# A change to a kernel

A Trainium2 kernel in Tile. Each change is traced through the code before it is run; then its result is given, and at the end why.

## The inputs

From the reference program:

~~~python
D_MODEL = 1024
BATCH = 1
SEQ = 1024
DEPTH = 2
N_A = max(1, DEPTH // 2)
N_B = DEPTH - N_A
D_RNN = 1280
RNN_BLOCKS = 10
RNN_BW = D_RNN // RNN_BLOCKS
CONV_WIDTH = 4
LRU_C = 8.0
N_HEADS = 8
QK_NOPE = 128
QK_ROPE = 64
V_DIM = 128
KV_RANK = 256
Q_RANK = 384
ROPE_THETA = 10000.0
Q_BLOCK = 128
ATTN_SCALE = (QK_NOPE + QK_ROPE) ** -0.5
EPS = 1e-6
kernel_name = "yoco_rglru_mla_hybrid"
_drawn_inputs = setup_inputs
def setup_inputs(seed: int = 0) -> dict:
    key = jax.random.key(seed)
    ks = jax.random.split(key, 24)
    f32 = jnp.float32
    nrm = lambda k, shape, fan_in: jax.random.normal(k, shape, f32) * (fan_in ** -0.5)
    gain = lambda k, shape: 1.0 + 0.02 * jax.random.normal(k, shape, f32)
    small = lambda k, shape: 0.01 * jax.random.normal(k, shape, f32)
    u = jax.random.uniform(ks[8], (N_A, D_RNN), f32, 0.9, 0.999)
    a0 = u ** (1.0 / LRU_C)
    lam = jnp.log(a0) - jnp.log1p(-a0)
    return {
        "x": jax.random.normal(ks[0], (BATCH, SEQ, D_MODEL), f32),
        "norm_a": gain(ks[1], (N_A, D_MODEL)),
        "w_in_a": nrm(ks[2], (N_A, D_MODEL, 2 * D_RNN), D_MODEL),
        "conv_w": nrm(ks[3], (N_A, CONV_WIDTH, D_RNN), CONV_WIDTH),
        "conv_b": small(ks[4], (N_A, D_RNN)),
        "w_rg": nrm(ks[5], (N_A, RNN_BLOCKS, RNN_BW, RNN_BW), RNN_BW),
        "b_rg": small(ks[6], (N_A, D_RNN)),
        "w_ig": nrm(ks[7], (N_A, RNN_BLOCKS, RNN_BW, RNN_BW), RNN_BW),
        "b_ig": small(ks[9], (N_A, D_RNN)),
        "lru_lambda": lam,
        "w_out_a": nrm(ks[10], (N_A, D_RNN, D_MODEL), D_RNN),
        "norm_kv": gain(ks[11], (D_MODEL,)),
        "w_dkv": nrm(ks[12], (D_MODEL, KV_RANK + QK_ROPE), D_MODEL),
        "kv_norm": gain(ks[13], (KV_RANK,)),
        "w_uk": nrm(ks[14], (KV_RANK, N_HEADS, QK_NOPE), KV_RANK),
        "w_uv": nrm(ks[15], (KV_RANK, N_HEADS, V_DIM), KV_RANK),
        "norm_b": gain(ks[16], (N_B, D_MODEL)),
        "w_in_b": nrm(ks[17], (N_B, D_MODEL, Q_RANK + N_HEADS * V_DIM), D_MODEL),
        "q_norm": gain(ks[18], (N_B, Q_RANK)),
        "w_uq": nrm(ks[19], (N_B, Q_RANK, N_HEADS, QK_NOPE + QK_ROPE), Q_RANK),
        "w_out_b": nrm(ks[20], (N_B, N_HEADS * V_DIM, D_MODEL), N_HEADS * V_DIM),
        "final_norm": gain(ks[21], (D_MODEL,)),
    }
def setup_inputs(seed=0):
    import zlib
    import numpy as np
    out = dict(_drawn_inputs(seed))
    spreads = {}
    factors = {'norm_a': 5.453,
     'b_rg': 8.0,
     'b_ig': 8.0,
     'norm_kv': 8.0,
     'kv_norm': 8.0,
     'norm_b': 8.0,
     'q_norm': 8.0,
     'final_norm': 2.748}
    for name, (base, spread) in spreads.items():
        noise = np.random.default_rng([zlib.crc32(name.encode()), seed]).standard_normal(out[name].shape)
        drawn = base * np.exp(spread * noise) if base else spread * noise
        out[name] = __import__('jax').numpy.asarray(drawn.astype(out[name].dtype))
    for name, factor in factors.items():
        out[name] = (out[name] * factor).astype(out[name].dtype)
    return out
~~~

## The kernel

This version passes the check below.

~~~python
from contextlib import ExitStack
import numpy as np
import concourse.bass as bass
import concourse.tile as tile
from concourse import mybir
from concourse.masks import make_identity
F32 = mybir.dt.float32
F32R = mybir.dt.float32r
AF = mybir.ActivationFunctionType
ALU = mybir.AluOpType
AX = mybir.AxisListType
PSUM = bass.MemoryType.PSUM
DRAM = bass.MemoryType.DRAM
S = 1024
D = 1024
NKT = 8
NCT = 10
NH = 8
EPS = 1e-6
SCALE = 192 ** -0.5
NEG = -1e30
P = 128
NPAGES = 36
NSPILL = 6
WPRI = 100
GSIG = 0
WOUT_AT = (0, 2, 4)
DPART = ((0, 0, 2), (0, 2, 4), (0, 4, 6), (1, 0, 2), (1, 2, 4), (1, 4, 6))
PEORD = 0
TLS = 0
DEPQ = "gpsimd"
LOOK = 2
KQ_AT = (0, 1, 1, 1, 0, 1, 0, 0)
V0_AT = (1, 1, 1, 1, 0)
V_AT = (0, 0, 0, 0, 0, 0, 1, 1)
D_AT = (0, 1, 1, 1, 1, 1, 1, 1)
PVD = 1
VQB = 4
TF = 2
HW = 512
_E = mybir.EngineType
SPN = (14, 5)
PG1 = 1
CHUNKS = ((0, 512), (512, 256), (768, 256))
FINAL = ((0, 2, "vector", "sync"), (6, 8, "gpsimd", "scalar"), (2, 4, "vector", "sync"), (4, 6, "vector", "sync"))
GADD = (1, 3)
MAN0 = "SAD"
NA, CW, CB, BR, BI, LAM, NKV, KVN, NB, QN, FN, NVEC = 0, 8, 48, 58, 68, 78, 88, 96, 98, 106, 109, 117
def trunk(tc, xT, wina, vecs, wgate, wouta, winc, wuk, wuv, wuq, wuqr, woutb, rope, outT, dbg=None):
    nc = tc.nc
    V, A, T, G = nc.vector, nc.scalar, nc.tensor, nc.gpsimd
    dbg = dbg or {}
    DQ = getattr(nc, DEPQ)
    es = ExitStack()
    if PEORD:
        es.enter_context(tc.manual_schedule(engines={mybir.EngineType.PE}))
    con = es.enter_context(tc.tile_pool(name="con", bufs=1))
    pgs = es.enter_context(tc.tile_pool(name="pgs", bufs=NPAGES))
    wp = es.enter_context(tc.tile_pool(name="wp", bufs=4))
    dp = es.enter_context(tc.tile_pool(name="dp", bufs=1, space=DRAM))
    uid = [0]
    def nm(s):
        uid[0] += 1
        return f"{s}_{uid[0]}"
    def page(dt=F32R):
        return pgs.tile([P, S], dt, tag="pg", name=nm("pg"))
    def f(ap):
        return ap.bitcast(F32)
    def hl(src, hi, lo):
        A.activation(out=hi, in_=src, func=AF.Copy)
        V.tensor_tensor(out=lo, in0=src, in1=f(hi), op=ALU.subtract)
    def wload(src, n, gain=None, tag="w", pool=wp, rb=2, hb=4, pri=True, cast=False):
        with tc.high_priority(offset=WPRI if pri else 0):
            raw = pool.tile([P, n], F32, tag=tag + "r", bufs=rb, name=nm("wr"))
            hi = pool.tile([P, n], F32R, tag=tag + "h", bufs=hb, name=nm("wh"))
            lo = pool.tile([P, n], F32R, tag=tag + "l", bufs=hb, name=nm("wl"))
            nc.sync.dma_start(out=raw, in_=src)
            if gain is not None:
                k = n // P
                r3 = raw.rearrange("p (k m) -> p k m", m=P)
                V.tensor_tensor(out=r3, in0=r3, in1=gain.unsqueeze(2).to_broadcast([P, k, P]), op=ALU.mult)
            if cast:
                G.dma_start(out=hi, in_=src)
                V.tensor_tensor(out=lo, in0=raw, in1=f(hi), op=ALU.subtract)
            else:
                hl(raw, hi, lo)
        return hi, lo
    def wtile(src, nk, gain=None, step=4, cast=False):
        ks = []
        for k0 in range(0, nk, step):
            k1 = min(nk, k0 + step)
            hi, lo = wload(src[:, k0 * P:k1 * P], (k1 - k0) * P, None if gain is None else gain[:, k0:k1], cast=cast)
            for k in range(k1 - k0):
                ks.append((hi[:, k * P:(k + 1) * P], lo[:, k * P:(k + 1) * P]))
        return ks
    def mm3(ps, w, r, first, last):
        T.matmul(out=ps, lhsT=w[0], rhs=r[0], start=first, stop=False)
        T.matmul(out=ps, lhsT=w[0], rhs=r[1], start=False, stop=False)
        T.matmul(out=ps, lhsT=w[1], rhs=r[0], start=False, stop=last)
    def mmt(ps, ws, rs, sl, first=True, last=True):
        n = len(ws)
        for k in range(n):
            mm3(ps, ws[k], (rs[k][0][:, sl], rs[k][1][:, sl]), first and k == 0, last and k == n - 1)
    def hs(h):
        return slice(h * HW, (h + 1) * HW)
    vec = con.tile([P, NVEC], F32, name="vec")
    nc.sync.dma_start(out=vec, in_=vecs)
    tiny = con.tile([P, 1], F32, name="tiny")
    V.memset(tiny, 1e-30)
    atab = con.tile([P, 1], F32, name="atab")
    onesd = con.tile([P, P], F32, name="onesd")
    V.memset(onesd, 1.0)
    onesr = con.tile([P, P], F32R, name="onesr")
    V.tensor_copy(out=onesr, in_=onesd)
    def rstd(acc_half, out, ps, inv, y, u, parts=None):
        if parts is None:
            T.matmul(out=ps, lhsT=onesd, rhs=acc_half, start=True, stop=True)
        else:
            hl(acc_half, *parts)
            T.matmul(out=ps, lhsT=onesr, rhs=parts[0], start=True, stop=False)
            T.matmul(out=ps, lhsT=onesr, rhs=parts[1], start=False, stop=True)
        newton(out, ps, inv, y, u)
    def newton(out, ps, inv, y, u):
        A.activation(out=y, in_=ps, func=AF.Abs_reciprocal_sqrt, scale=inv)
        V.tensor_tensor(out=u, in0=y, in1=y, op=ALU.mult)
        V.scalar_tensor_tensor(out=u, in0=ps, scalar=inv, in1=u, op0=ALU.mult, op1=ALU.mult)
        V.scalar_tensor_tensor(out=out, in0=u, scalar=-3.0, in1=y, op0=ALU.add, op1=ALU.mult)
    def sumsq(acc, sq, first, n):
        if first:
            V.scalar_tensor_tensor(out=acc, in0=acc, scalar=EPS * n / P, in1=sq, op0=ALU.add, op1=ALU.add)
        else:
            V.tensor_tensor(out=acc, in0=acc, in1=sq, op=ALU.add)
    def byr(out, src, r):
        V.scalar_tensor_tensor(out=out, in0=src, scalar=-0.5, in1=r, op0=ALU.mult, op1=ALU.mult)
    ident = con.tile([P, P], F32, name="ident")
    make_identity(nc, ident)
    mask = con.tile([P, P], F32, name="mask")
    G.memset(mask, 0.0)
    G.affine_select(out=mask, in_=mask, compare_op=ALU.is_ge, fill=NEG, base=0, pattern=[[-1, P]], channel_multiplier=1)
    pr_ = ExitStack()
    rbp = pr_.enter_context(tc.tile_pool(name="rbp", bufs=1))
    pa = ExitStack()
    ta = pa.enter_context(tc.tile_pool(name="ta", bufs=2))
    pp = ExitStack()
    psp = pp.enter_context(tc.tile_pool(name="psp", bufs=8, space=PSUM))
    def tt(dt=F32):
        return ta.tile([P, HW], dt, tag="t", bufs=14, name=nm("t"))
    def pst():
        return psp.tile([P, HW], F32, tag="ps", name=nm("ps"))
    spc = con.tile([P, 2, NCT], F32, name="spc")
    lam = vec[:, LAM:LAM + NCT]
    def softplus():
        tl_ = [con.tile([P, NCT], F32, name=f"sp{i}") for i in range(5)]
        ti = con.tile([P, NCT], mybir.dt.int32, name="spi")
        y, n, fr, p_, q = tl_
        V.tensor_scalar(out=y, in0=lam, scalar1=-1.0, scalar2=None, op0=ALU.mult)
        yield
        V.tensor_tensor(out=y, in0=y, in1=lam, op=ALU.min)
        yield
        V.tensor_scalar(out=y, in0=y, scalar1=-87.0, scalar2=None, op0=ALU.max)
        yield
        V.tensor_scalar(out=n, in0=y, scalar1=1.4426950408889634, scalar2=None, op0=ALU.mult)
        yield
        V.tensor_copy(out=ti, in_=n)
        yield
        V.tensor_copy(out=n, in_=ti)
        yield
        V.scalar_tensor_tensor(out=fr, in0=n, scalar=-0.693359375, in1=y, op0=ALU.mult, op1=ALU.add)
        yield
        V.scalar_tensor_tensor(out=fr, in0=n, scalar=2.12194440e-4, in1=fr, op0=ALU.mult, op1=ALU.add)
        yield
        c = 1.0
        cs = []
        for k in range(1, 13):
            c /= k
            cs.append(c)
        V.tensor_scalar(out=p_, in0=fr, scalar1=cs[-1], scalar2=None, op0=ALU.mult)
        yield
        for k in range(len(cs) - 2, -1, -1):
            V.scalar_tensor_tensor(out=p_, in0=p_, scalar=cs[k], in1=fr, op0=ALU.add, op1=ALU.mult)
            yield
        V.tensor_scalar(out=n, in0=n, scalar1=127.0, scalar2=8388608.0, op0=ALU.add, op1=ALU.mult)
        yield
        V.tensor_copy(out=ti, in_=n)
        yield
        V.scalar_tensor_tensor(out=y, in0=p_, scalar=1.0, in1=ti.bitcast(F32), op0=ALU.add, op1=ALU.mult)
        yield
        V.tensor_scalar(out=n, in0=y, scalar1=2.0, scalar2=None, op0=ALU.add)
        yield
        V.reciprocal(out=fr, in_=n)
        yield
        V.tensor_tensor(out=fr, in0=fr, in1=y, op=ALU.mult)
        yield
        V.tensor_tensor(out=q, in0=fr, in1=fr, op=ALU.mult)
        yield
        V.tensor_scalar(out=p_, in0=q, scalar1=1.0 / 19, scalar2=None, op0=ALU.mult)
        yield
        for k in (17, 15, 13, 11, 9, 7, 5, 3):
            V.scalar_tensor_tensor(out=p_, in0=p_, scalar=1.0 / k, in1=q, op0=ALU.add, op1=ALU.mult)
            yield
        V.scalar_tensor_tensor(out=p_, in0=p_, scalar=1.0, in1=fr, op0=ALU.add, op1=ALU.mult)
        yield
        V.tensor_scalar(out=n, in0=lam, scalar1=-1.0, scalar2=0.0, op0=ALU.mult, op1=ALU.max)
        yield
        V.scalar_tensor_tensor(out=n, in0=p_, scalar=2.0, in1=n, op0=ALU.mult, op1=ALU.add)
        yield
        for i, s in enumerate((-8.0, 8.0)):
            V.tensor_scalar(out=spc[:, i, :], in0=n, scalar1=s, scalar2=None, op0=ALU.mult)
            yield
    accp = rbp.tile([P, S], F32, tag="rb", bufs=1, name="accp")
    wx, wg, xs, xrs = [], [], [], []
    def xload(k):
        xr = page(F32)
        nc.sync.dma_start(out=xr, in_=xT[:, k, :])
        xrs.append(xr)
    def xsplit(k):
        g = vec[:, NA + k:NA + k + 1]
        xh, xl = page(), page()
        A.activation(out=xh, in_=xrs[k], func=AF.Copy, scale=g)
        V.scalar_tensor_tensor(out=xl, in0=xrs[k], scalar=g, in1=f(xh), op0=ALU.mult, op1=ALU.subtract)
        xs.append((xh, xl))
    def wraw(src, k0):
        raw = wp.tile([P, 4 * P], F32, tag="wr", bufs=2, name=nm("wr"))
        nc.sync.dma_start(out=raw, in_=src[:, k0 * P:(k0 + 4) * P])
        return raw
    def wsplit(raw, ks):
        hi = wp.tile([P, 4 * P], F32R, tag="wh", bufs=4, name=nm("wh"))
        lo = wp.tile([P, 4 * P], F32R, tag="wl", bufs=4, name=nm("wl"))
        hl(raw, hi, lo)
        ks += [(hi[:, k * P:(k + 1) * P], lo[:, k * P:(k + 1) * P]) for k in range(4)]
    def squares(k):
        if k == 0:
            A.activation(out=accp, in_=xrs[k], func=AF.Square)
        else:
            A.activation(out=xrs[k], in_=xrs[k], func=AF.Square)
            if k in GADD:
                G.tensor_tensor(out=accp, in0=accp, in1=xrs[k], op=ALU.add)
            else:
                sumsq(accp, xrs[k], k == 7, D)
    warm = pst()
    for i in range(14):
        T.matmul(out=warm[:, 0:P], lhsT=onesd, rhs=onesd, start=True, stop=True)
    rb = accp
    with tc.manual_schedule(engines={dict(S=_E.SP, A=_E.Activation, D=_E.DVE, P=_E.PE, G=_E.Pool)[c] for c in MAN0}):
        A.activation(out=atab, in_=onesd[:, 0:1], func=AF.Abs_reciprocal_sqrt)
        sp = softplus()
        def step(n):
            for _ in range(n):
                next(sp, None)
        xload(0)
        r = [wraw(wina[0], 0)]
        r.append(wraw(wina[NCT], 0))
        xload(1)
        xload(2)
        xload(3)
        step(SPN[0])
        xsplit(0)
        wsplit(r[0], wx)
        wsplit(r[1], wg)
        r = [wraw(wina[0], 4), wraw(wina[NCT], 4)]
        for k in range(4, NKT):
            xload(k)
        xsplit(1)
        step(SPN[1])
        squares(0)
        xsplit(2)
        step(SPN[1])
        squares(1)
        xsplit(3)
        step(SPN[1])
        wsplit(r[0], wx)
        wsplit(r[1], wg)
        step(SPN[1])
        for k in range(4, NKT):
            xsplit(k)
            step(SPN[1])
            squares(k - 2)
            step(SPN[1])
        ws = wload(wgate[0], 2 * P, tag="s", pool=ta, rb=1, hb=1)
        squares(6)
        squares(7)
        step(99)
        ps0 = [pst() for _ in range(4)]
        for k in range(NKT):
            for i in range(4):
                mm3(ps0[i], (wx, wg)[i // 2][k], (xs[k][0][:, hs(i % 2)], xs[k][1][:, hs(i % 2)]), k == 0, k == NKT - 1)
        for h in range(2):
            t1, t2 = tt(), tt()
            rstd(accp[:, hs(h)], rb[:, hs(h)], pst(), 1.0 / D, t1, t2)
    ys = []
    def conv(ct, ps):
        cwv = [vec[:, CW + NCT * j + ct:CW + NCT * j + ct + 1] for j in range(4)]
        cbv = vec[:, CB + ct:CB + ct + 1]
        xcs = []
        xb_prev = None
        for h in range(2):
            xb = ta.tile([P, 3 + HW], F32, tag="xb", name=nm("xb"))
            if h == 0:
                V.memset(xb[:, 0:3], 0.0)
            else:
                V.tensor_copy(out=xb[:, 0:3], in_=xb_prev[:, HW:HW + 3])
            byr(xb[:, 3:], ps[h], rb[:, hs(h)])
            xb_prev = xb
            xc = tt()
            A.activation(out=xc, in_=xb[:, 3:], func=AF.Identity, scale=cwv[3], bias=cbv)
            for j in (2, 1, 0):
                V.scalar_tensor_tensor(out=xc, in0=xb[:, j:j + HW], scalar=cwv[j], in1=xc, op0=ALU.mult, op1=ALU.add)
            xch = tt(F32R)
            xcl = tt(F32R)
            hl(xc, xch, xcl)
            xcs.append((xc, xch, xcl))
        return xcs
    def gates_a(ct, wg, pgs_):
        gt = page(F32)
        for h in range(2):
            if pgs_ is None:
                pg = pst()
                mmt(pg, wg, xs, hs(h))
            else:
                pg = pgs_[h]
            gf = gt[:, hs(h)]
            byr(gf, pg, rb[:, hs(h)])
            if GSIG:
                sg = tt()
                A.activation(out=sg, in_=gf, func=AF.Sigmoid)
                V.tensor_tensor(out=gf, in0=gf, in1=sg, op=ALU.mult)
            else:
                A.activation(out=gf, in_=gf, func=AF.Silu)
        return gt
    def rgig(ct, ws, xcs):
        rgh, rgl = ws
        st = []
        for h in range(2):
            xc, xch, xcl = xcs[h]
            pr, pi = pst(), pst()
            mm3(pr, (rgh[:, 0:P], rgl[:, 0:P]), (xch, xcl), True, True)
            mm3(pi, (rgh[:, P:], rgl[:, P:]), (xch, xcl), True, True)
            thr, thi = tt(), tt()
            A.activation(out=thr, in_=pr, func=AF.Sigmoid, bias=vec[:, BR + ct:BR + ct + 1])
            A.activation(out=thi, in_=pi, func=AF.Sigmoid, bias=vec[:, BI + ct:BI + ct + 1])
            V.tensor_tensor(out=xc, in0=xc, in1=thi, op=ALU.mult)
            st.append((xc, thr))
        return st
    def tail(ct, st, gt):
        av = []
        for h in range(2):
            xc, thr = st[h]
            th, a_ = tt(), tt()
            A.activation(out=th, in_=thr, func=AF.Tanh, scale=spc[:, 1, ct:ct + 1])
            A.activation(out=a_, in_=thr, func=AF.Exp, scale=spc[:, 0, ct:ct + 1])
            A.activation(out=thr, in_=a_, func=AF.Square)
            V.scalar_tensor_tensor(out=thr, in0=thr, scalar=1.0, in1=th, op0=ALU.add, op1=ALU.mult)
            av.append(a_)
        yh, yl = page(), page()
        for h in range(2):
            b_, thr = st[h]
            A.activation(out=thr, in_=thr, func=AF.Sqrt, bias=tiny)
            V.tensor_tensor(out=b_, in0=b_, in1=thr, op=ALU.mult)
            V.tensor_tensor_scan(out=b_, data0=av[h], data1=b_, initial=0.0 if h == 0 else st[0][0][:, HW - 1:HW],
                                 op0=ALU.mult, op1=ALU.add)
            gf = gt[:, hs(h)]
            V.tensor_tensor(out=gf, in0=gf, in1=b_, op=ALU.mult)
            hl(gf, yh[:, hs(h)], yl[:, hs(h)])
        ys.append((yh, yl))
    prev = None
    for ct in range(NCT):
        ps = ps0[:2] if ct == 0 else psn
        pg1 = pg1 if ct == 1 else None
        if ct:
            ws = wload(wgate[ct], 2 * P, tag="s", pool=ta, rb=1, hb=1, cast=True)
        if ct + 1 < NCT:
            wx = wtile(wina[ct + 1], NKT, cast=True)
        else:
            wo = wtile(wouta[0], NCT)
        xcs = conv(ct, ps)
        gt = gates_a(ct, wg, (ps0[2:], pg1, None)[min(ct, 2)])
        if prev is not None:
            tail(*prev)
        if ct + 1 < NCT:
            wg = wtile(wina[NCT + ct + 1], NKT, cast=True)
            psn = [pst(), pst()]
            for h in range(2):
                mmt(psn[h], wx, xs, hs(h))
            if ct == 0:
                pg1 = [pst(), pst()]
                for h in range(PG1):
                    mmt(pg1[h], wg, xs, hs(h))
            prev = (ct, rgig(ct, ws, xcs), gt)
            if ct == 0:
                for h in range(PG1, 2):
                    mmt(pg1[h], wg, xs, hs(h))
    pso = [pst(), pst()]
    for h in range(2):
        mmt(pso[h], wo[:8], ys, hs(h), last=False)
    tail(ct, rgig(ct, ws, xcs), gt)
    if 'y' in dbg:
        for ct in range(NCT):
            nc.sync.dma_start(out=dbg['y'][ct, 0], in_=f(ys[ct][0]))
            nc.sync.dma_start(out=dbg['y'][ct, 1], in_=f(ys[ct][1]))
    gkv, gb = vec[:, NKV:NKV + NKT], vec[:, NB:NB + NKT]
    order = [(winc[m], NKT, gkv if m < 3 else gb) for m in range(6 + NH)]
    wq_ = []
    def wnext():
        if order:
            wq_.append(wtile(*order.pop(0)))
        return wq_.pop(0)
    x1d = dp.tile([NKT, P, S], F32, name="x1d")
    xs1 = [(page(), page()) for _ in range(NKT)]
    acc1 = rbp.tile([P, S], F32, tag="rb", bufs=1, name="acc1")
    def out_a(dt, h, po):
        xr = ta.tile([P, HW], F32, tag="xb", name=nm("xr"))
        nc.sync.dma_start(out=xr, in_=xT[:, dt, hs(h)])
        x1 = tt()
        V.tensor_tensor(out=x1, in0=po, in1=xr, op=ALU.add)
        hl(x1, xs1[dt][0][:, hs(h)], xs1[dt][1][:, hs(h)])
        DQ.dma_start(out=x1d[dt, :, hs(h)], in_=x1)
        if dt == 0:
            A.activation(out=acc1[:, hs(h)], in_=x1, func=AF.Square)
        else:
            sq = tt()
            A.activation(out=sq, in_=x1, func=AF.Square)
            sumsq(acc1[:, hs(h)], sq, dt == 1, D)
    w1 = wtile(wouta[1], NCT)
    ps1 = [pst(), pst()]
    for h in range(2):
        mmt(ps1[h], w1[:8], ys, hs(h), last=False)
    for dt, w, pp_ in ((0, wo, pso), (1, w1, ps1)):
        for h in range(2):
            mmt(pp_[h], w[8:], ys[8:], hs(h), first=False)
            out_a(dt, h, pp_[h])
    for dt in range(2, NKT):
        w = wtile(wouta[dt], NCT)
        if dt + 1 == NKT:
            wq_.append(wtile(*order.pop(0)))
        for h in range(2):
            po = pst()
            mmt(po, w, ys, hs(h))
            out_a(dt, h, po)
    if 'x1' in dbg:
        for k in range(NKT):
            nc.sync.dma_start(out=dbg['x1'][k, 0], in_=f(xs1[k][0]))
            nc.sync.dma_start(out=dbg['x1'][k, 1], in_=f(xs1[k][1]))
    pa.close()
    pc = ExitStack()
    tcp = pc.enter_context(tc.tile_pool(name="tcp", bufs=2, reuse_waits="tile"))
    cs = tcp.tile([P, S], F32, name="cs", bufs=1)
    sn = tcp.tile([P, S], F32, name="sn", bufs=1)
    nc.sync.dma_start(out=cs, in_=rope[0])
    nc.sync.dma_start(out=sn, in_=rope[1])
    def parts2():
        return [tcp.tile([P, HW], F32R, tag=t, name=nm(t)) for t in ("th", "tl")]
    def lowrank(n):
        return ([(page(), page()) for _ in range(n)], [page(F32) for _ in range(n)],
                [tcp.tile([P, HW], F32, tag=f"acc{h}", name=nm("acc"), bufs=1) for h in range(2)])
    def raw_in(st, j, h, ps):
        _, ts, acc = st
        t = ts[j][:, hs(h)]
        byr(t, ps, r1[:, hs(h)])
        if j == 0:
            A.activation(out=acc[h], in_=t, func=AF.Square)
        else:
            sq = tcp.tile([P, HW], F32, tag="t1", name=nm("sq"))
            A.activation(out=sq, in_=t, func=AF.Square)
            sumsq(acc[h], sq, j == 1, P * len(ts))
    def normed(st, gcol, fac):
        out, ts, acc = st
        n = len(ts)
        gs = tcp.tile([P, n], F32, tag="gs", name=nm("gs"))
        V.tensor_scalar(out=gs, in0=vec[:, gcol:gcol + n], scalar1=-0.5 * fac, scalar2=None, op0=ALU.mult)
        for h in range(2):
            t1 = tcp.tile([P, HW], F32, tag="t1", name=nm("t1"))
            t2 = tcp.tile([P, HW], F32, tag="t2", name=nm("t2"))
            rstd(acc[h], acc[h], pst(), 1.0 / (P * n), t1, t2, parts2())
            for j in range(n):
                t = ts[j][:, hs(h)]
                V.scalar_tensor_tensor(out=t, in0=t, scalar=gs[:, j:j + 1], in1=acc[h], op0=ALU.mult, op1=ALU.mult)
                hl(t, out[j][0][:, hs(h)], out[j][1][:, hs(h)])
        return out
    r1 = acc1
    skv = lowrank(2)
    pk = [[pst(), pst()] for _ in range(2)]
    for j in range(2):
        w = wnext()
        if j == 0:
            for h in range(2):
                mmt(pk[j][h], w[:7], xs1, hs(h), last=False)
            for h in range(2):
                mmt(pk[j][h], w[7:], xs1[7:], hs(h), first=False)
        else:
            for h in range(2):
                mmt(pk[j][h], w, xs1, hs(h))
    for h in range(2):
        t1 = tcp.tile([P, HW], F32, tag="t1", name=nm("t1"))
        t2 = tcp.tile([P, HW], F32, tag="t2", name=nm("t2"))
        rstd(acc1[:, hs(h)], r1[:, hs(h)], pst(), 1.0 / D, t1, t2, parts2())
    for j in range(2):
        for h in range(2):
            raw_in(skv, j, h, pk[j][h])
    sgn = con.tile([P, 1], F32, name="sgn")
    for j in range(4):
        V.memset(sgn[32 * j:32 * j + 32, :], -1.0 if j % 2 == 0 else 1.0)
    w = wnext()
    R1, R2 = page(), page()
    for h in range(2):
        ps = pst()
        mmt(ps, w, xs1, hs(h))
        ta_ = tcp.tile([P, HW], F32, tag="ka", name=nm("ka"))
        tb_ = tcp.tile([P, HW], F32, tag="kb", name=nm("kb"))
        byr(ta_, ps, r1[:, hs(h)])
        for j in range(4):
            i = j ^ 1
            DQ.dma_start(out=tb_[32 * j:32 * j + 32, :], in_=ta_[32 * i:32 * i + 32, :])
        V.tensor_tensor(out=ta_, in0=ta_, in1=cs[:, hs(h)], op=ALU.mult)
        V.scalar_tensor_tensor(out=tb_, in0=tb_, scalar=sgn, in1=sn[:, hs(h)], op0=ALU.mult, op1=ALU.mult)
        V.tensor_tensor(out=ta_, in0=ta_, in1=tb_, op=ALU.add)
        hl(ta_, R1[:, hs(h)], R2[:, hs(h)])
    ckv = normed(skv, KVN, 1.0)
    sq_ = lowrank(3)
    for j in range(3):
        w = wnext()
        for h in range(2):
            ps = pst()
            mmt(ps, w, xs1, hs(h))
            raw_in(sq_, j, h, ps)
    gd = dp.tile([NH, P, S], F32, name="gd")
    def gate_b(j):
        w = wnext()
        gt = page(F32)
        for h in range(2):
            ps = pst()
            mmt(ps, w, xs1, hs(h))
            g = gt[:, hs(h)]
            byr(g, ps, r1[:, hs(h)])
            t = tcp.tile([P, HW], F32, tag="t1", name=nm("tg"))
            A.activation(out=t, in_=g, func=AF.Sigmoid)
            V.tensor_tensor(out=g, in0=g, in1=t, op=ALU.mult)
        DQ.dma_start(out=gd[j], in_=gt)
    gate_b(0)
    cq = normed(sq_, QN, SCALE)
    gate_b(1)
    qsd = dp.tile([4, 2 * P, S], F32, name="qsd")
    for g in range(2):
        wa, wb = wtile(wuqr[2 * g], 3), wtile(wuqr[2 * g + 1], 3)
        for h in range(2):
            pA, pB = pst(), pst()
            mmt(pA, wa, cq, hs(h))
            mmt(pB, wb, cq, hs(h))
            for c, (o1, o2, op) in enumerate(((cs, sn, ALU.subtract), (sn, cs, ALU.add))):
                t1 = tcp.tile([P, HW], F32, tag="t1", name=nm("t1"))
                t2 = tcp.tile([P, HW], F32, tag="t2", name=nm("t2"))
                V.tensor_tensor(out=t1, in0=pA, in1=o1[:, hs(h)], op=ALU.mult)
                V.tensor_tensor(out=t2, in0=pB, in1=o2[:, hs(h)], op=ALU.mult)
                V.tensor_tensor(out=t1, in0=t1, in1=t2, op=op)
                th = tcp.tile([P, HW], F32R, tag="th", name=nm("th"))
                tl = tcp.tile([P, HW], F32R, tag="tl", name=nm("tl"))
                hl(t1, th, tl)
                DQ.dma_start(out=qsd[c, g * P:(g + 1) * P, hs(h)], in_=f(th))
                DQ.dma_start(out=qsd[2 + c, g * P:(g + 1) * P, hs(h)], in_=f(tl))
    for j in range(2, NH):
        gate_b(j)
    pc.close()
    pr_.close()
    pp.close()
    pt = ExitStack()
    tp = pt.enter_context(tc.tile_pool(name="tp", bufs=2, reuse_waits="tile"))
    pss = es.enter_context(tc.tile_pool(name="pss", bufs=2, space=PSUM, reuse_waits="tile"))
    def pm():
        return pss.tile([P, HW], F32, tag="pm", bufs=4, name=nm("pm"))
    vt = {}
    def kq(hd):
        wk, wq = wtile(wuk[hd], 2), wtile(wuq[hd], 3)
        k, q = (page(), page()), (page(), page())
        qs = tp.tile([P, S], F32R, tag="qs", name=nm("qs"))
        for c in range(4):
            nc.sync.dma_start(out=f(qs[32 * c:32 * c + 32, :]), in_=qsd[c, 32 * hd:32 * hd + 32, :])
        def proj(w, src, dst, h):
            ps = pm()
            mmt(ps, w, src, hs(h))
            hl(ps, dst[0][:, hs(h)], dst[1][:, hs(h)])
        work = [lambda a=a, h=h: proj(*a, h) for a in ((wq, cq, q), (wk, ckv, k)) for h in range(2)]
        return (k, q, qs), work
    def vals(pair, half):
        if half == 0:
            vt[pair] = []
        uh, ul = wload(wuv[pair], 512)
        t = (page(), page())
        vt[pair].append(t)
        def piece(sp):
            ps = pm()
            for sb in range(2):
                o = ps[:, sb * 256:(sb + 1) * 256]
                c0 = (half * 4 + sp * 2 + sb) * P
                for kt in range(2):
                    ch, cl = ckv[kt][0][:, c0:c0 + P], ckv[kt][1][:, c0:c0 + P]
                    u = slice(kt * 256, (kt + 1) * 256)
                    T.matmul(out=o, lhsT=ch, rhs=uh[:, u], start=kt == 0, stop=False)
                    T.matmul(out=o, lhsT=ch, rhs=ul[:, u], start=False, stop=False)
                    T.matmul(out=o, lhsT=cl, rhs=uh[:, u], start=False, stop=kt == 1)
            hl(ps, t[0][:, hs(sp)], t[1][:, hs(sp)])
        return [lambda sp=sp: piece(sp) for sp in range(2)]
    def scores(hd, qb, k, q, qs):
        nk = (qb + 1) * P
        ps = pss.tile([P, S], F32, tag="s", name=nm("s"))
        ql = slice(qb * P, nk)
        o = P if nk == 5 * P else 0
        sc = ps[:, o:o + nk]
        for c0, c1 in ((0, min(nk, HW - o)), (HW - o, nk)):
            if c0 >= c1:
                continue
            c = slice(c0, c1)
            T.matmul(out=sc[:, c], lhsT=q[0][:, ql], rhs=k[0][:, c], start=True, stop=False)
            T.matmul(out=sc[:, c], lhsT=q[0][:, ql], rhs=k[1][:, c], start=False, stop=False)
            T.matmul(out=sc[:, c], lhsT=q[1][:, ql], rhs=k[0][:, c], start=False, stop=False)
            T.matmul(out=sc[:, c], lhsT=qs[:, ql], rhs=R1[:, c], start=False, stop=False)
            T.matmul(out=sc[:, c], lhsT=qs[:, ql], rhs=R2[:, c], start=False, stop=True)
        V.tensor_tensor(out=sc[:, ql], in0=sc[:, ql], in1=mask, op=ALU.add)
        m = tp.tile([P, 1], F32, tag="m", bufs=4, name=nm("m"))
        V.tensor_reduce(out=m, in_=sc, axis=AX.X, op=ALU.max, negate=True)
        p_ = page(F32)
        l = tp.tile([P, 1], F32, tag="l", bufs=4, name=nm("l"))
        A.activation(out=p_[:, 0:nk], in_=sc, func=AF.Exp, bias=m, accum_out=l)
        V.reciprocal(out=l, in_=l)
        V.tensor_scalar(out=p_[:, 0:nk], in0=p_[:, 0:nk], scalar1=l, scalar2=None, op0=ALU.mult)
        return p_
    def transposes(qb, p_, pts):
        for b0 in range(0, qb + 1, 4):
            b1 = min(qb + 1, b0 + 4)
            ps = pm()
            for b in range(b0, b1):
                T.transpose(out=ps[:, (b - b0) * P:(b - b0 + 1) * P], in_=p_[:, b * P:(b + 1) * P], identity=ident)
            th, tl = pts[b0 // 4]
            c = (qb % 4) * P
            src = ps[:, 0:(b1 - b0) * P].rearrange("p (k q) -> p k q", q=P)
            hl(src, th[:, 0:b1 - b0, c:c + P], tl[:, 0:b1 - b0, c:c + P])
    def pv(hd, g, pts):
        ps = pm()
        v = vt[hd // 2]
        nb = 4 * (g + 1)
        for b in range(nb):
            c = slice(max(0, b - 4 * g) * P, HW)
            vs = slice((b % 4) * 256 + (hd % 2) * P, (b % 4) * 256 + (hd % 2) * P + P)
            vh, vl = v[b // 4][0][:, vs], v[b // 4][1][:, vs]
            th, tl = pts[b // 4][0][:, b % 4, c], pts[b // 4][1][:, b % 4, c]
            T.matmul(out=ps[:, c], lhsT=vh, rhs=th, start=b == 0, stop=False)
            T.matmul(out=ps[:, c], lhsT=vh, rhs=tl, start=False, stop=False)
            T.matmul(out=ps[:, c], lhsT=vl, rhs=th, start=False, stop=b == nb - 1)
        y = gates[hd][:, hs(g)]
        V.tensor_tensor(out=y, in0=ps, in1=y, op=ALU.mult)
        if g == 0:
            ysb[hd] = (page(), page())
        hl(y, ysb[hd][0][:, hs(g)], ysb[hd][1][:, hs(g)])
        if hd < NSPILL and g == 1:
            for i in range(2):
                DQ.dma_start(out=ysd[hd, i], in_=f(ysb[hd][i]))
    gates = []
    ysb = [None] * NH
    ysd = dp.tile([NSPILL, 2, P, S], F32, name="ysd")
    def yload(hd):
        ysb[hd] = (page(), page())
        for i in range(2):
            nc.sync.dma_start(out=f(ysb[hd][i]), in_=ysd[hd, i])
    wob = []
    def wout(dt):
        w = (page(), page())
        for c in range(2):
            raw = wp.tile([P, HW], F32, tag="wr", bufs=2, name=nm("wr"))
            nc.sync.dma_start(out=raw, in_=woutb[dt, :, hs(c)])
            if c == 0:
                G.dma_start(out=w[0], in_=woutb[dt])
            V.tensor_tensor(out=w[1][:, hs(c)], in0=raw, in1=f(w[0][:, hs(c)]), op=ALU.subtract)
        wob.append([(w[0][:, k * P:(k + 1) * P], w[1][:, k * P:(k + 1) * P]) for k in range(NKT)])
    ahead = {}
    def dpart(dt, k0, k1):
        if k0 == 0:
            ahead[dt] = pm()
        mmt(ahead[dt], wob[dt][k0:k1], ysb[k0:k1], hs(0), first=k0 == 0, last=False)
    heads = {}
    heads[0], kqwork = kq(0)
    for wk in kqwork:
        wk()
    kqwork = []
    vwork = vals(0, 0) + vals(0, 1)
    dwork = []
    items = [(hd, qb) for hd in range(NH) for qb in range(8)]
    pend = {}
    pts = {}
    late = []
    for i in range(LOOK):
        pend[items[i]] = scores(*items[i], *heads[0])
    for i, (hd, qb) in enumerate(items):
        if qb == 0:
            gt = page(F32)
            nc.sync.dma_start(out=gt, in_=gd[hd])
            gates.append(gt)
            if hd + 1 < NH:
                heads[hd + 1], kqwork = kq(hd + 1)
            else:
                dwork = [lambda a=a: dpart(*a) for a in DPART]
        if qb == VQB and hd // 2 + 1 < NH // 2:
            vwork = vals(hd // 2 + 1, hd % 2)
        if i + LOOK < len(items):
            nh = items[i + LOOK]
            if nh[1] == 0 and nh[0]:
                while kqwork:
                    kqwork.pop(0)()
            pend[nh] = scores(*nh, *heads[nh[0]])
        for wl, n in ((kqwork, KQ_AT[qb]), (vwork, V0_AT[qb] if hd == 0 and qb < 5 else V_AT[qb]), (dwork, D_AT[qb])):
            for _ in range(min(n, len(wl))):
                wl.pop(0)()
        g = qb // 4
        if qb % 4 == 0:
            pts[hd, g] = [tuple(tp.tile([P, 4, HW], F32R, tag=f"pt{i}", name=nm("pt")) for i in range(2)) for _ in range(g + 1)]
        if late and i - late[0][0] >= PVD:
            pv(*late.pop(0)[1:])
        transposes(qb, pend.pop((hd, qb)), pts[hd, g])
        if qb % 4 == 3:
            late.append((i, hd, g, pts.pop((hd, g))))
        if hd == NH - 1:
            for j in range(2 * qb, min(2 * qb + 2, NSPILL)):
                yload(j)
            if qb in WOUT_AT:
                wout(len(wob))
    while late:
        pv(*late.pop(0)[1:])
    while dwork:
        dwork.pop(0)()
    for dt in range(len(wob), NKT):
        wout(dt)
    pt.close()
    pd = ExitStack()
    td = pd.enter_context(tc.tile_pool(name="td", bufs=2, reuse_waits="tile"))
    fn = td.tile([P, NKT], F32, name="fn", bufs=1)
    V.tensor_scalar(out=fn, in0=vec[:, FN:FN + NKT], scalar1=-0.5, scalar2=None, op0=ALU.mult)
    def root(n, ps, out):
        t1 = td.tile([P, n], F32, tag="t1", name=nm("t1"))
        t2 = td.tile([P, n], F32, tag="t2", name=nm("t2"))
        newton(out, ps, 1.0 / D, t1, t2)
    def final(c, n, x2s, acc):
        ps = pm()[:, 0:n]
        T.matmul(out=ps, lhsT=onesd, rhs=acc, start=True, stop=True)
        root(n, ps, acc)
        for dt in range(NKT):
            V.scalar_tensor_tensor(out=x2s[dt], in0=x2s[dt], scalar=fn[:, dt:dt + 1], in1=acc, op0=ALU.mult, op1=ALU.mult)
            nc.sync.dma_start(out=outT[dt, :, c], in_=x2s[dt])
    todo = None
    for c0, n in CHUNKS:
        c = slice(c0, c0 + n)
        lastc = c0 + n == S
        x2s = []
        acc = td.tile([P, n], F32, tag="acc", name=nm("acc"))
        if lastc:
            xl = []
            for d in (0, 4):
                pg = page(F32)[:, 0:4 * n].rearrange("p (d s) -> p d s", s=n)
                nc.sync.dma_start(out=pg, in_=x1d[d:d + 4, :, c].rearrange("d p s -> p d s"))
                xl.append(pg)
        for dt in range(NKT):
            if lastc:
                x2 = xl[dt // 4][:, dt % 4, :]
            else:
                x2 = td.tile([P, n], F32, tag="x2", name=nm("x2"), bufs=12)
                nc.sync.dma_start(out=x2, in_=x1d[dt, :, c])
            k0 = 0
            if c0 == 0 and dt in ahead:
                po = ahead[dt]
                k0 = max(a[2] for a in DPART if a[0] == dt)
            else:
                po = pm()[:, 0:n]
            mmt(po, wob[dt][k0:], ysb[k0:], c, first=k0 == 0)
            V.tensor_tensor(out=x2, in0=po, in1=x2, op=ALU.add)
            if dt == 0:
                A.activation(out=acc, in_=x2, func=AF.Square)
            else:
                sq = td.tile([P, n], F32, tag="sq", name=nm("sq"))
                A.activation(out=sq, in_=x2, func=AF.Square)
                if lastc and dt == NKT - 1:
                    ps = pm()[:, 0:n]
                    T.matmul(out=ps, lhsT=onesd, rhs=acc, start=True, stop=False)
                    T.matmul(out=ps, lhsT=onesd, rhs=sq, start=False, stop=True)
                else:
                    sumsq(acc, sq, dt == 1, D)
            if lastc:
                A.activation(out=x2, in_=x2, func=AF.Copy, scale=fn[:, dt:dt + 1])
            x2s.append(x2)
            if dt == 1 and todo:
                final(*todo)
        todo = (c, n, x2s, acc)
    root(n, ps, acc)
    for d0, d1, eng, q in FINAL:
        x = xl[d0 // 4][:, d0 % 4:d0 % 4 + d1 - d0, :]
        for dt in range(d1 - d0):
            getattr(nc, eng).tensor_tensor(out=x[:, dt, :], in0=x[:, dt, :], in1=acc, op=ALU.mult)
        getattr(nc, q).dma_start(out=outT[d0:d1, :, c].rearrange("d p s -> p d s"), in_=x)
    pd.close()
    es.close()
def layouts(i):
    a = {k: np.asarray(v) for k, v in i.items()}
    c = np.ascontiguousarray
    def tiles(w, mt):
        k, m = w.shape
        return c(w.reshape(k // P, P, m // mt, mt).transpose(2, 1, 0, 3).reshape(m // mt, P, -1))
    def cols(v):
        return v.reshape(-1, P).T
    o = {}
    o["xT"] = c(a["x"][0].T.reshape(NKT, P, S).transpose(1, 0, 2))
    o["wina"] = tiles(a["w_in_a"][0], P)
    vec = [cols(a["norm_a"][0])] + [cols(a["conv_w"][0][j]) for j in range(4)]
    vec += [cols(a[n][0]) for n in ("conv_b", "b_rg", "b_ig", "lru_lambda")]
    vec += [cols(a["norm_kv"]), cols(a["kv_norm"]), cols(a["norm_b"][0]), cols(a["q_norm"][0]), cols(a["final_norm"])]
    o["vecs"] = c(np.concatenate(vec, axis=1))
    o["wgate"] = c(np.concatenate([a["w_rg"][0], a["w_ig"][0]], axis=2))
    o["wouta"] = tiles(a["w_out_a"][0], P)
    dkv, inb = a["w_dkv"], a["w_in_b"][0]
    o["winc"] = tiles(np.concatenate([dkv, dkv[:, 256:], inb], axis=1), P)
    o["wuk"] = tiles(a["w_uk"].reshape(256, -1), P)
    o["wuv"] = tiles(a["w_uv"].reshape(256, -1), 256)
    uq = a["w_uq"][0]
    o["wuq"] = tiles(c(uq[:, :, :128]).reshape(384, -1), P)
    r = uq[:, :, 128:].reshape(384, 2, 4, 2, 32).transpose(0, 1, 3, 2, 4)
    o["wuqr"] = tiles(c(r).reshape(384, 512), P)
    o["woutb"] = tiles(a["w_out_b"][0], P)
    inv = (10000.0 ** (-np.arange(0, 64, 2) / 64.0)).astype(np.float32)
    ang = np.arange(S, dtype=np.float32)[None, :] * np.tile(inv, 4)[:, None]
    o["rope"] = c(np.stack([np.cos(ang), np.sin(ang)]).astype(np.float32))
    return o
def kernel(**inputs):
    import concourse.bacc as _bacc
    from concourse.bass_utils import run_bass_kernel_spmd as _run
    arrays = layouts(inputs)
    nc = _bacc.Bacc("TRN2", target_bir_lowering=False, num_devices=1)
    args = [nc.dram_tensor(n, v.shape, mybir.dt.from_np(v.dtype), kind="ExternalInput").ap() for n, v in arrays.items()]
    out = nc.dram_tensor("outT", (NKT, P, S), F32, kind="ExternalOutput").ap()
    with tile.TileContext(nc, schedule_with_timeline_sim=bool(TLS)) as tc:
        trunk(tc, *args, out)
    r = _run(nc, [arrays], core_ids=[0])
    y = r.results[0]["outT"].reshape(D, S)
    return np.ascontiguousarray(y.T)[None]
~~~

## The check

Each version is built for the chip and then run in the instruction-level simulator with its race detector on. The run must end, and the outputs must be finite and agree with the reference within bounds. A version can fail by a data race, a semaphore race, a deadlock, NaN or inf, wrong values, a read of memory that it has not written, or a refusal by the build. The simulator fills memory that was never written with NaN and refuses most reads of bytes that still belong to an earlier tile. Tile gives a tile its slot at its first write; tiles of one tag take their slots in the order in which the code first writes them, while other ready work may be reordered; a deadlock over slots is found when the kernel is built. The race detector takes semaphore waits and drains, with what follows from them, as order. Queue order serves between TensorE's matmuls and transposes, except in the row-tile case below; on another engine it does not order a compute instruction's write after an earlier compute instruction's read, whatever the distance. It also counts as data races, when nothing orders them, two engines on one PSUM bank and 32-partition quadrant, reads included; two matmuls from different row tiles of one tiling mode into one bank and quadrant; and two Pool instructions in which different Q7 cores both read or both write the same 16 partitions, the cores being counted from each operand's start partition. A wait on an engine's compute instruction covers its earlier compute instructions. Most reads of SBUF or PSUM bytes last written under another tensor's name are refused, padding included.

## Change 1, to the kernel above

~~~diff
--- before.py
+++ after.py
@@ -24,18 +24,18 @@
 NSPILL = 6
 WPRI = 100
 GSIG = 0
-WOUT_AT = (0, 2, 4)
+WOUT_AT = (0, 1, 3)
 DPART = ((0, 0, 2), (0, 2, 4), (0, 4, 6), (1, 0, 2), (1, 2, 4), (1, 4, 6))
 PEORD = 0
 TLS = 0
 DEPQ = "gpsimd"
 LOOK = 2
-KQ_AT = (0, 1, 1, 1, 0, 1, 0, 0)
-V0_AT = (1, 1, 1, 1, 0)
+KQ_AT = (1, 0, 1, 0, 2, 0, 0, 0)
+V0_AT = (1, 1, 1, 1)
 V_AT = (0, 0, 0, 0, 0, 0, 1, 1)
 D_AT = (0, 1, 1, 1, 1, 1, 1, 1)
 PVD = 1
-VQB = 4
+VQB = 3
 TF = 2
 HW = 512
 _E = mybir.EngineType
@@ -697,14 +697,14 @@
             else:
                 dwork = [lambda a=a: dpart(*a) for a in DPART]
         if qb == VQB and hd // 2 + 1 < NH // 2:
-            vwork = vals(hd // 2 + 1, hd % 2)
+            vwork += vals(hd // 2 + 1, hd % 2)
         if i + LOOK < len(items):
             nh = items[i + LOOK]
             if nh[1] == 0 and nh[0]:
                 while kqwork:
                     kqwork.pop(0)()
             pend[nh] = scores(*nh, *heads[nh[0]])
-        for wl, n in ((kqwork, KQ_AT[qb]), (vwork, V0_AT[qb] if hd == 0 and qb < 5 else V_AT[qb]), (dwork, D_AT[qb])):
+        for wl, n in ((kqwork, KQ_AT[qb]), (vwork, V0_AT[qb] if hd == 0 and qb < 4 else V_AT[qb]), (dwork, D_AT[qb])):
             for _ in range(min(n, len(wl))):
                 wl.pop(0)()
         g = qb // 4
~~~

### Trace

1. The diff, hunk by hunk.
 - `WOUT_AT` (0,2,4) → (0,1,3): the second and third `wout` in head 7 move earlier. Touches tag "pg" (36 slots) and "wr" (2).
 - `KQ_AT` → (1,0,1,0,2,0,0,0): moves the projections of the next head's q and k. Touches "pg", PSUM "pm" and the "wh"/"wl" lifetimes.
 - `V0_AT` loses its trailing 0, and the guard becomes `qb < 4`.
 - `VQB` 4 → 3: `vals` loads its weights one block earlier.
 - `vwork =` → `vwork +=`.

2. Could value pieces be lost or come late? In head 0, `vwork` begins with 4 pieces. Blocks 0, 1 and 2 pop one each. At qb 3, `vwork += vals(1, 0)` makes 1+2 entries, and `V0_AT[3]` = 1 pops piece (half 1, sp 1). `V_AT[4..7]` = 0,0,1,1 pops the two new ones. `pv(0,0)` runs at qb 4 and reads half 0, written at qb 0 and 1. `pv(0,1)` runs in head 1 at qb 0 and reads half 1, written at qb 2 and 3. A plain assignment would have dropped a piece here; the `+=` keeps it. In head 1 the list is empty at qb 3, and both pieces of `vals(1,1)` go at 6 and 7. The last one, `vals(3,1)`, is finished in head 5, before `pv(6,0)`. `V0_AT[qb]` is never indexed past 3.

3. Is the next head's k/q complete before `scores(hd+1, 0)`, traced at qb 6? The work list is q h0, q h1, k h0, k h1. It pops 1 at qb 0, 1 at qb 2 and 2 at qb 4, four in all. The flush `while kqwork` at qb 6 finds it empty. Every column is written before its read.

4. Weight slots, 4 each for "wh" and "wl". Code order is wk0, wq0, v00, v01, wk1, wq1, v10. The first four fill the slots; wk1 and wq1 take those of wk0 and wq0, whose work ran before the loop. For v10 at qb 3, v00 was finished at qb 1 and wq1 at qb 2. Live are v01, wk1 and v10: three. Head 1 at qb 0 loads wk2 and wq2 after v10 ended at qb 7. At its qb 3 the live set is wk2 and v11. No load waits on later code.

5. Pages in the middle, head 1 at qb 5: R1/R2 2, ckv 4, cq 6, k/q of head 1 4, of head 2 4, v pair 0 4, v pair 1 half 0 2, gate 1, ysb[1] 2, p_ 3 = 32. At qb 6 and 7 head 1's k/q are gone and v half 1 adds 2, giving 30. At head 1's qb 0, with gate 0 and ysb[0] still alive and q of head 2 already written, the sum is 12+4+2+4+2+2+2+3 = 31. All are below 36.

6. Pages in head 7, where `wout` moved. ckv and cq end with kq(7) in head 6. Standing: R 2, k/q 4, v pair 3 4, gate 1, ysb[6] 2 = 13.
 - qb 0: `yload` 0,1 add 4 and `wout` adds 2: 19, plus p_.
 - qb 1: +4 +2 = 25.
 - qb 2: +4 = 29.
 - qb 3: after `transposes` p_ of blocks 4 and 5 are alive; `wout` gives 31+2 = 33.
 - qb 4: `scores(7,6)` makes p_ three, 34. Then `pv(7,0)` writes ysb[7] while p_ of block 4 is still held: 36. That is exactly `NPAGES`.
 - qb 5: block 4's p_ was released, so `scores(7,7)` takes the count from 35 back to 36.

7. Does something missed make it 37? gates[6] ended with `pv(6,1)` at head 7's qb 0, popped since `i - late[0][0]` is 1. k/q of head 6 ended with `scores(6,7)`. ysb[5] was spilled in head 6. The old order also came to 36 at qb 5, by the same tally. Past qb 5, the k/q and R pages have had their last reader, so the count falls. Every wanted slot is freed by earlier code.

8. Does `dpart` find its inputs? (0,0,2) at qb 1 needs wob[0] and ysb 0,1 from qb 0. (0,2,4) at qb 2 needs ysb 2,3 from qb 1. (0,4,6) at qb 3 needs ysb 4,5 from qb 2. (1,0,2) at qb 4 needs wob[1], now from qb 1. `wout(len(wob))` keeps dt in order 0,1,2, and the tail loop goes on at 3.

9. PSUM: "pm" has 4 slots. `ahead[0]` and `ahead[1]` hold two only in head 7, where `kqwork` and `vwork` are empty, leaving two for `transposes` and `pv`. The two projections at qb 4 are consumed by their own `hl`. Each accumulation group still has a tile of its own, so no group's start clears another's bits.

10. Weighing: no new operand or engine appears, only order. The riskiest point is ysb[7]'s pages at head 7, qb 4, closed by `pgs` with `bufs=NPAGES` = 36 against a count of 36. The vwork overlap is closed by `+=`. The forecast is a pass, with a small remainder for the page tally.

Verdict before the run: it passes the check (chance of passing: 91 in 100).

### Result

The version passed the check.

## Why change 1 passed

A near version read memory that it had not written, or went out of bounds:

~~~text
RuntimeError: Attempt to read data for sbuf tensor pg_876_4624 (id: 755) accessed memory that's potentially conflicting with
  - pg_469_2426 (line 66, 
~~~

From that version to this one:

~~~diff
--- before.py
+++ after.py
@@ -32,5 +32,5 @@
 LOOK = 2
 KQ_AT = (1, 0, 1, 0, 2, 0, 0, 0)
-V0_AT = (1, 1, 1, 1, 0)
+V0_AT = (1, 1, 1, 1)
 V_AT = (0, 0, 0, 0, 0, 0, 1, 1)
 D_AT = (0, 1, 1, 1, 1, 1, 1, 1)
@@ -698,5 +698,5 @@
                 dwork = [lambda a=a: dpart(*a) for a in DPART]
         if qb == VQB and hd // 2 + 1 < NH // 2:
-            vwork = vals(hd // 2 + 1, hd % 2)
+            vwork += vals(hd // 2 + 1, hd % 2)
         if i + LOOK < len(items):
             nh = items[i + LOOK]
@@ -705,5 +705,5 @@
                     kqwork.pop(0)()
             pend[nh] = scores(*nh, *heads[nh[0]])
-        for wl, n in ((kqwork, KQ_AT[qb]), (vwork, V0_AT[qb] if hd == 0 and qb < 5 else V_AT[qb]), (dwork, D_AT[qb])):
+        for wl, n in ((kqwork, KQ_AT[qb]), (vwork, V0_AT[qb] if hd == 0 and qb < 4 else V_AT[qb]), (dwork, D_AT[qb])):
             for _ in range(min(n, len(wl))):
                 wl.pop(0)()
~~~

The easiest place to break is head 0 at qb 3. `vwork` starts with four pieces from `vals(0, 0) + vals(0, 1)`. `V0_AT` pops one at qb 0, 1 and 2, so when `VQB = 3` fires one is left: half 1, `sp` 1. `vwork += vals(hd // 2 + 1, hd % 2)` keeps it in front of the two new pieces, and `V0_AT[3]` = 1 runs it in that same block. `pv(0, 1)`, in head 1 at qb 0, reads those columns for b = 6 and 7.

The near version has the same `VQB` but `vwork = vals(...)`, which discards that piece. The upper 512 columns of both half-1 value pages are then never written, though `piece` for `sp` 0 has given the pages their slots. The message reports a read of `pg_876_4624` meeting bytes of `pg_469_2426`, likely that value page and the slot's earlier owner. The deciding rule is the message's: most reads of bytes still belonging to an earlier tile are refused, and this one was. The `V0_AT` and `qb < 4` edits only shift to `V_AT[4]`, also 0, so they change nothing. The former `VQB` of 4 protected the plain assignment, because the list was empty by then.

Page demand in head 7 reaches 36 of `NPAGES = 36` at qb 4 and 5 and does not exceed it.

On a chip. No chip run of this version is shown, and a pass in the simulator leaves that open.

The trace in hindsight. One sentence of step 9 is false: not every accumulation group has a tile of its own. In `piece`, the groups of `sb` 0 and 1 share one `pm` tile, and the second group's `start` clears the bits that the first set in that bank; this is harmless, because the first group is complete by then. Step 2 decided the case: three pieces popped, one left, kept by `+=`. Its remark that a plain assignment "would have dropped a piece here" is what the near run shows. Recounts agree: step 5 gives 32, 30 and 31, and step 6 gives 19, 25, 29, 33, 34, 36 and 36. Step 5 leaves out head 2 at qb 0, which comes to 33, still below 36. The pass settles the doubt over the full page pool in steps 6 and 7, and over the weight slots in step 4, as far as the build and simulator go.

To carry over. When a refill of a deferred-work list moves earlier, count the pops before the new refill point; if any entry remains, either run it before the refill, as `while kqwork` does, or let the refill append, and a kept entry must still run before the first read of what it writes.
